# A change to a kernel

A Trainium2 kernel in raw Bass. Each change is traced through the code before it is run; then its result is given, and at the end why.

## The inputs

From the reference program:

~~~python
D_MODEL = 2048
BATCH = 1
SEQ = 512
DEPTH = 1
DEC_BATCH = 8
DEC_SEQ = 8
PAST_LEN = 512
PAGE_SIZE = 128
H_RET = 8
DK_RET = 128
DV_RET = 256
RET_CHUNK = 128
H_SB = 8
D_SB = 128
SB_BLOCK = 128
SB_BIAS_INIT = -8.0
ROPE_BASE = 10000.0
EPS_RMS = 1e-6
EPS_GN = 1e-5
W_RET_QK = H_RET * DK_RET
W_RET_V = H_RET * DV_RET
W_SB = H_SB * D_SB
SPLITS = (W_RET_QK, W_RET_QK, W_RET_V, W_RET_V, W_SB, W_SB, W_SB, W_SB, D_MODEL, D_MODEL)
IN_COLS = 2 * W_RET_QK + 2 * W_RET_V + 4 * W_SB + 2 * D_MODEL
kernel_name = 'retention_stickbreaking_gated_hybrid_step'
_drawn_inputs = setup_inputs
def setup_inputs(seed: int = 0) -> dict:
    key = jax.random.key(seed)
    ks = jax.random.split(key, 14)
    n_pages = PAST_LEN // PAGE_SIZE
    n_used = DEC_BATCH * n_pages
    n_pool = n_used + n_used // 4
    f32 = jnp.float32
    x_prompt = jax.random.normal(ks[0], (BATCH, SEQ, D_MODEL), f32)
    x_sample = jax.random.normal(ks[1], (DEC_BATCH, DEC_SEQ, D_MODEL), f32)
    state_ret = 0.5 * jax.random.normal(ks[2], (DEPTH, DEC_BATCH, H_RET, DK_RET, DV_RET), f32)
    cache_sb_k = jax.random.normal(ks[3], (DEPTH, n_pool, PAGE_SIZE, H_SB, D_SB), f32)
    cache_sb_v = jax.random.normal(ks[4], (DEPTH, n_pool, PAGE_SIZE, H_SB, D_SB), f32)
    page_table = jax.random.permutation(ks[5], n_pool)[:n_used].reshape(DEC_BATCH, n_pages).astype(jnp.int32)
    norm_gain = 1.0 + 0.01 * jax.random.normal(ks[6], (DEPTH, D_MODEL), f32)
    w_in = jax.random.normal(ks[7], (DEPTH, D_MODEL, IN_COLS), f32) * D_MODEL ** -0.5
    sb_bias = SB_BIAS_INIT + 0.1 * jax.random.normal(ks[13], (DEPTH, H_SB), f32)
    ret_gn_gain = 1.0 + 0.01 * jax.random.normal(ks[8], (DEPTH, W_RET_V), f32)
    w_ret_proj = jax.random.normal(ks[9], (DEPTH, W_RET_V, D_MODEL), f32) * W_RET_V ** -0.5
    w_sb_proj = jax.random.normal(ks[10], (DEPTH, W_SB, D_MODEL), f32) * W_SB ** -0.5
    w_out = jax.random.normal(ks[11], (DEPTH, D_MODEL, D_MODEL), f32) * D_MODEL ** -0.5
    final_norm_gain = 1.0 + 0.01 * jax.random.normal(ks[12], (D_MODEL,), f32)
    return {'x_prompt': x_prompt, 'x_sample': x_sample, 'state_ret': state_ret,
            'cache_sb_k': cache_sb_k, 'cache_sb_v': cache_sb_v, 'page_table': page_table,
            'norm_gain': norm_gain, 'w_in': w_in, 'sb_bias': sb_bias, 'ret_gn_gain': ret_gn_gain,
            'w_ret_proj': w_ret_proj, 'w_sb_proj': w_sb_proj, 'w_out': w_out,
            'final_norm_gain': final_norm_gain}
def setup_inputs(seed=0):
    import zlib
    import numpy as np
    out = dict(_drawn_inputs(seed))
    spreads = {}
    factors = {'cache_sb_k': 8.0,
     'cache_sb_v': 8.0,
     'norm_gain': 3.785,
     'sb_bias': 8.0,
     'ret_gn_gain': 8.0,
     'w_sb_proj': 8.0,
     'final_norm_gain': 5.807}
    for name, (base, spread) in spreads.items():
        noise = np.random.default_rng([zlib.crc32(name.encode()), seed]).standard_normal(out[name].shape)
        drawn = base * np.exp(spread * noise) if base else spread * noise
        out[name] = __import__('jax').numpy.asarray(drawn.astype(out[name].dtype))
    for name, factor in factors.items():
        out[name] = (out[name] * factor).astype(out[name].dtype)
    return out
~~~

## The kernel

This version passes the check below. Parts that the changes do not touch are left out, as marked.

~~~python
from contextlib import ExitStack
import numpy as np
import concourse.bass as bass
from concourse import mybir
F32 = mybir.dt.float32
F32R = mybir.dt.float32r
I32 = mybir.dt.int32
ALU = mybir.AluOpType
ACT = mybir.ActivationFunctionType
P = 128
D_MODEL = 2048
SEQ = 512
NB, TS = 8, 8
NS = NB * TS
T = SEQ + NS
# ... lines 16 to 18 left out
DV = 256
PAGES = 4
KT = D_MODEL // P
QK = 4
# ... lines 23 to 30 left out
ZS0, ZN0, ZW = 1280, 1536, 1600
# ... lines 32 to 38 left out
    return out | {"acc_act0": act0, "acc_act1": act1, "acc_dve0": dve0, "acc_dve1": dve1,
                  "acc_read0": act0 + dve0, "acc_read1": act1 + dve1} | more
PER_SB = {k: 2 * v for k, v in _PAIR.items()} | dict(
    z_act0=6, z_act1=1, z_act2=1, z_act3=5, z_dve1=5, z_dve2=5, z_dve3=4, z_read0=6, z_read1=6, z_read2=6, z_read3=9,
    qs=1, zq_ready=2, o_ev=1, lh_done=4, ll_done=3, w_ln=4, l_raw=3, l_ready=3, x_raw=3, x_ready=3, a_ready=4,
    kn=2, vn=2, s_masked=2, ls_low=1, k_out=32, v_out=32, br=1, b_out=16, gate_raw=1, ln_made=1, sig_made=1,
# ... lines 45 to 51 stand in the diff
class Tally:
    def __init__(self, eng, sems):
        self.eng, self.sems, self.n, self.loop = eng, sems, {}, None
    def value(self, name):
        n = self.n.get(name, 0)
        if self.loop is None:
            return n
        i, first, each, _ = self.loop
        return i * each.get(name, 0) + (n - first * each.get(name, 0))
    def take(self, name, k=1):
        self.n[name] = self.n.get(name, 0) + k
        self.eng.wait_ge(self.sems[name], self.value(name))
    def room(self, name, k=1):
        v = self.value(name)
        if not (isinstance(v, int) and v <= 0):
            self.eng.wait_ge(self.sems[name], v)
        self.n[name] = self.n.get(name, 0) + k
# ... lines 69 to 78 left out
    def enter(self, i, first, each):
        self.loop = (i, first, each, dict(self.n))
    def leave(self, turns):
        _, _, each, before = self.loop
        for name, n in self.n.items():
            one = n - before.get(name, 0)
            assert one == (each.get(name, 0) if one else 0), (name, one, each.get(name, 0))
            self.n[name] = before.get(name, 0) + one * turns
        self.loop = None
def build(nc, x_prompt, x_sample, state_ret, cache_k, cache_v, page_table, norm_gain, w_in, sb_bias, gn_gain,
# ... lines 89 to 91 left out
    with ctx:
# ... lines 93 to 96 left out
        S = {n: ctx.enter_context(nc.semaphore(n)) for n in names}
# ... lines 98 to 105 left out
        XH, _ = sb("XH", [P, KT, T], F32R)
        XL, _ = sb("XL", [P, KT, T], F32R)
        t_at = top[0]
        TH, tl_at = sb("TH", [P, 3, 8, HALF], F32R)
        TL, _ = sb("TL", [P, 3, 8, HALF], F32R)
        raw_at = top[0]
        RAW, _ = sb("RAW", [P, 5, 8, P])
        HI, _ = sb("HI", [P, 3, 8, P], F32R)
        LO, _ = sb("LO", [P, 3, 8, P], F32R)
        IDENT, _ = sb("IDENT", [P, P])
        SBB, _ = sb("SBB", [P, H])
        BIAS, _ = sb("BIAS", [P, 1])
        PT, _ = sb("PT", [1, NB * PAGES], I32)
        SSQ, _ = sb("SSQ", [P, 8])
        RSTD, _ = sb("RSTD", [P, 8])
        ws = top[0]
        XN, _ = sb("XN", [P, 5, D_MODEL], at=t_at)
        JUNK, _ = sb("JUNK", [P, D_MODEL], at=raw_at + 2 * 4096)
        QK_, at = sb("QK_", [P, 2, T], at=ws)
        VG, at = sb("VG", [P, 2, T], at=at)
        KN, _ = sb("KN", [P, 5, P], at=at)
        GS_T, _ = sb("GS_T", [P, 2, T], at=at)
        LH, at = sb("LH", [P, ZS0], F32R, at=at)
        NGB, _ = sb("NGB", [P, D_MODEL], at=at)
        RLR, _ = sb("RLR", [P, 8, T], at=at)
        RLB, _ = sb("RLB", [P, 8, T], F32R, at=at)
        KV, at = sb("KV", [P, NB, 4 * P], at=at)
        UO, _ = sb("UO", [P, 2, P], at=at)
        OV, _ = sb("OV", [P, 2, P], at=at)
        ZQ, at = sb("ZQ", [P, 4 * P], at=at)
        RHB, _ = sb("RHB", [P, 8, T], F32R, at=at)
        T1R, _ = sb("T1R", [P, 8, HALF], at=at)
        NGR, _ = sb("NGR", [1, D_MODEL], at=at)
        ZZ, at = sb("ZZ", [P, ZW + 24], at=at)
        LO_, _ = sb("LO_", [P, ZS0], F32R, at=at)
        LL, at = sb("LL", [P, ZW], at=at)
        VN, at = sb("VN", [P, 5, P], at=at)
        QS, at = sb("QS", [P, NS + 24], at=at)
        MATSR, at = sb("MATSR", [P, 2, P], F32R, at=at)
        GG, at = sb("GG", [P, T], at=at)
        KEEP, at = sb("KEEP", [P, 2, NS], at=at)
# ... lines 147 to 149 left out
        TLR, _ = sb("TLR", [P, 3, 8, HALF], at=tl_at)
# ... lines 151 to 155 left out
        RTT, _ = sb("RTT", [P, 2, T], at=at)
# ... lines 157 to 162 left out
        RVT, _ = sb("RVT", [P, 2, T], at=at)
# ... lines 164 to 168 left out
        KD, _ = sb("KD", [P, 4, P], at=at)
        VREP, _ = sb("VREP", [P, 2, 2, 4, 4, TS], at=at)
        VHI, _ = sb("VHI", [P, 2, DV], F32R, at=at + 2048)
        VALL, _ = sb("VALL", [P, 2, DV], at=at + 4096)
# ... lines 173 to 175 left out
        KREP, _ = sb("KREP", [P, 2, 4, 4, TS], at=at)
        KOP, at = sb("KOP", [P, 2, P], F32R, at=at)
        VOP, at = sb("VOP", [P, 2, DV], F32R, at=at)
# ... lines 179 to 202 left out
        GT, _ = sb("GT", [P, 2, T], at=t_at + 50688)
# ... lines 204 to 207 left out
        Z = [ctx.enter_context(nc.psum_tensor(f"Z{s}", [P, 512], F32)) for s in range(4)]
        def acc(s):
            return ACC[s][:, :, 0:HALF]
        def one(ap):
            return ap.rearrange("p (o n) -> p o n", o=1)
# ... lines 213 to 218 left out
        def x_part(kh, th, low=False):
# ... lines 220 to 227 left out
        def _(sp):
            t = Tally(sp, S)
            rot = [0]
            def weights(w, col, half):
                s = rot[0] % 2
                rot[0] += 1
                t.room(f"raw_free{s}")
                src = w[half * 1024:(half + 1) * 1024, bass.ds(col, P)].rearrange("(k p) n -> p k n", p=P)
                sp.dma_start(RAW[:, s], src).then_inc(S[f"raw_in{s}"], 16)
# ... lines 237 to 283 left out
            def pair(w, c1, c2):
                upper_blocks(w, c1, c2)
                lower_blocks(w, c1, c2)
# ... lines 287 to 467 left out
            weights(w_ret[0], 0, 0)
            t.past("lo_made", 6)
            weights(w_ret[0], 0, 1)
            t.skip("lo_made", 7)
            gates_out(d_gr, 12, RQK, 0)
# ... lines 473 to 496 stand in the diff
            block_of(w_out[0], P, 0, 3, "a21_in")
            couple(6)
            block_of(w_out[0], P, 1, 4, "a22_early")
            couple(7)
            def residual(c):
# ... lines 502 to 515 left out
            for k in range(1, 8):
                upper_blocks(w_out[0], 2 * k * P, (2 * k + 1) * P)
                if k == 1:
                    sp.wait_ge(S["lows_made"], 23)
                    sp.wait_ge(S["mg_used"], KT)
# ... lines 521 to 543 left out
        def _(pe):
# ... lines 545 to 605 left out
            for g in range(4):
                t.room(f"z_read{g}")
                pe.matmul(Z[g][:, :], VN[0:1, 0, :], NGR[0:1, g * 512:(g + 1) * 512], start=True, stop=True)\
                    .then_inc(S[f"z_dve{g}"], 1)
# ... lines 610 to 613 left out
            OPER = [(x_part(0, 0), x_part(0, 0, True)), (TH[:, 0], TL[:, 0]), (TH[:, 1], TL[:, 1]),
# ... lines 615 to 644 left out
            def pair(after, oper=OPER, hook=None):
                for n in range(7):
                    product(n, oper, hook)
                    after(n)
                t.skip("hi_made", 7)
                t.skip("lo_made", 7)
                t.skip("comb", 7)
                t.skip("p1_copied")
# ... lines 653 to 683 left out
            def sb_attention(q):
# ... lines 685 to 701 left out
                if q == 1:
# ... lines 703 to 707 left out
                    mm.then_inc(S["z_dve2"], 1)
                    t.room("z_read3")
                    t.settle()
                    transpose(Z[3][0:NS, P:2 * P], VG[:, 0, SEQ:T]).then_inc(S["z_dve3"], 1)
# ... lines 712 to 714 left out
                if q == 4:
# ... lines 716 to 719 left out
                    suffix(0, 0, [1, 2, 3]).then_inc(S["z_dve2"], 1)
                    group_back()
                if q == 5:
                    t.room("z_read2")
                    suffix(1, 0, [2, 3]).then_inc(S["z_dve2"], 1)
                if q == 6:
                    t.room("z_read2")
                    suffix(2, 0, [3])
                    suffix(3, 256, []).then_inc(S["z_dve2"], 1)
# ... lines 729 to 732 left out
                if q == 9:
                    t.take("a_ready", 3)
                    t.take("vn", 2)
                    t.room("z_read2")
                    for j, (o, n) in enumerate(BLK):
                        mm = pe.matmul(Z[2][:, SEQ - n:SEQ], VN[:, j, :], ZZ[:, o:o + n], start=j == 0, stop=j == 3)
                    mm.then_inc(S["z_dve2"], 1)
                if q == 9:
# ... lines 741 to 758 stand in the diff
                    t.room("z_read3")
                    for g in range(2):
                        for c in range(PAGES + 1):
                            for j in range(4):
                                b = 4 * g + j
                                if c == 0:
                                    t.take(f"v_in{b}", 64)
                                a0 = (ZS0 + c * NS if c < PAGES else ZN0) + b * TS
                                mm = pe.matmul(Z[3][32 * j:32 * j + 32, g * P:(g + 1) * P], ZZ[:, a0:a0 + 32],
                                               KV[:, b, c * P:(c + 1) * P] if c < PAGES else VN[:, 4, :],
                                               start=c == 0, stop=c == PAGES)
                    mm.then_inc(S["z_dve3"], 1)
                if q == 12:
                    t.take("o_ev")
                    t.room("z_read3")
                    for g in range(2):
                        mm = transpose(Z[3][:, g * P:(g + 1) * P], OV[:, g, :])
                    mm.then_inc(S["z_dve3"], 1)
            def new_keys():
# ... lines 778 to 780 left out
                mm.then_inc(S["z_act0"], 1)
                t.room("z_read1")
                t.settle()
                transpose(Z[1][0:NS, 0:P], QK_[:, 1, SEQ:T]).then_inc(S["z_dve1"], 1)
            def sb_head(first, new):
                for u in range(2):
                    def after(n):
# ... lines 788 to 796 left out
            def nothing(n):
# ... lines 798 to 825 left out
            def chunk_outputs(g):
# ... lines 827 to 836 left out
                mm.then_inc(S[f"z_dve{g}"], 1)
            def sample_rows(g):
                t.take("st_in0", 32)
                t.take("st_in1", 32)
                if g == 0:
                    t.take("km")
                    t.room("z_read3")
                out = Z[3][:, g * DV:(g + 1) * DV]
                for m in range(2):
                    pe.matmul(out, POP[:, m, g, :, :].rearrange("p b n -> p (b n)"), VOP[:, m, :], start=m == 0, stop=False)
                for j in range(4):
                    b = 4 * g + j
                    mm = pe.matmul(out[32 * j:32 * j + 32, :], QM[:, b * TS:b * TS + 32], ST[:, j // 2, j % 2, :],
# ... lines 850 to 861 stand in the diff
                t.room(f"z_read{g}")
                for c in range(4):
                    mm = transpose(Z[g][:, c * P:(c + 1) * P], ON[:, c, g * P:(g + 1) * P])
                mm.then_inc(S[f"z_dve{g}"], 1)
            def ret_attention(n):
                if n in (1, 2):
# ... lines 868 to 875 stand in the diff
                    t.take("on", 2)
                    t.room("z_read3")
                    t.settle()
                    for q in range(4):
                        mm = transpose(Z[3][:, q * P:(q + 1) * P], ON[:, 4 + q // 2, q % 2 * P:(q % 2 + 1) * P])
                    mm.then_inc(S["z_dve3"], 1)
            def values_by_token():
                t.past("comb", 0)
                for g, z in ((0, 2), (1, 1)):
                    t.room(f"z_read{z}")
# ... lines 886 to 888 left out
            def sample_values():
# ... lines 890 to 895 left out
                mm.then_inc(S["z_act0"], 1)
            def query_key():
# ... lines 898 to 902 left out
                mm.then_inc(S["z_dve0"], 1)
# ... lines 904 to 906 left out
                mm.then_inc(S["z_act1"], 1)
# ... lines 908 to 916 left out
                mm.then_inc(S["z_dve3"], 1)
            def chunk_states():
                t.take("kd")
                t.take("rvn", 2)
                for z, cc in ((1, (0, 1)), (2, (2, 3))):
# ... lines 922 to 925 left out
                    mm.then_inc(S[f"z_dve{z}"], 1)
# ... lines 927 to 935 left out
            def head(attend):
                for u in range(3):
                    def after(n):
# ... lines 939 to 969 left out
            def back(k, src):
# ... lines 971 to 974 left out
                mm.then_inc(S[f"z_dve{k}"], 1)
                t.room(f"z_read{2 + k}")
                t.settle()
                transpose(Z[2 + k][0:NS, 0:P], src[:, k, SEQ:T]).then_inc(S[f"z_dve{2 + k}"], 1)
# ... lines 979 to 991 left out
            for p in range(1, 7):
                def after(n):
# ... lines 994 to 1037 left out
        def _(act):
# ... lines 1039 to 1077 left out
            def hi(n, first=False, pos=None):
# ... lines 1079 to 1092 left out
                act.activation(HI[:, SLOT[pos]], RAW[:, SRC[n]], ACT.Copy).then_inc(S["hi_made"], 1)
            def pair(dst, ready, after, first=False, made=0):
                for n in range(7):
                    if n >= made:
                        hi(n, first)
                    if n == 3:
                        ready()
                        t.past("prod", 1)
                        act.activation(dst[:, 0, 0:HALF], BANK[0], ACT.Copy).then_inc(S["p1_copied"], 1)
                    after(n)
                t.skip("prod", 7)
                t.skip("sum_made", 4)
                t.skip("comb", 7)
# ... lines 1106 to 1120 left out
            def evacuate(s, dst):
                t.take(f"acc_act{s}")
                act.activation(two(dst), acc(s), ACT.Copy).then_inc(S["h0_ev"], 1)
                act.drain().then_inc(S[f"acc_read{s}"], 1)
            def softplus(lo, hi_, parts):
# ... lines 1126 to 1129 left out
                act.activation(LL[:, lo:hi_], LL[:, lo:hi_], ACT.Ln, bias=1.0).then_inc(S["w_ln"], parts)
            def even_keys(b):
                t.take("z_act0")
                act.activation(KV[:, b, :], Z[0][:, :], ACT.Copy).then_inc(S["z_read0"], 1)
            def query_logits(copy):
                t.take("z_act3")
                act.activation(ZQ[:, :], Z[3][:, :], ACT.Copy).then_inc(S["zq_ready"], 1)
                act.drain().then_inc(S["z_read3"], 1)
            def logits_back(g):
# ... lines 1139 to 1143 left out
                act.drain().then_inc(S["z_read3"], 1)
            def weights_of(j):
                o, n = SEG[j]
                t.take("x_ready")
                act.activation(ZZ[:, o:o + n], ZZ[:, o:o + n], ACT.Exp).then_inc(S["a_ready"], 1)
            def sb_attention(n, a):
                if n == 2:
                    act.activation(BIAS[:, 0:1], SBB[:, bass.ds(a, 1)], ACT.Copy)
                    act.drain()
                    for g, (o, m) in enumerate(SEG):
                        t.take(f"z_act{g}")
                        act.activation(ZZ[:, o:o + m], Z[g][:, 0:m], ACT.Identity, scale=SCALE, bias=BIAS[:, 0:1])
                        act.drain().then_inc(S[f"z_read{g}"], 1)
# ... lines 1157 to 1159 left out
                    act.activation(QS[:, 0:NS], QK_[:, 0, SEQ:T], ACT.Copy).then_inc(S["qs"], 1)
                    act.drain().then_inc(S["z_read3"], 1)
# ... lines 1162 to 1164 left out
                if n == 4:
                    even_keys(2)
                    t.take("k_out", 32)
                    for o, m in SEG:
                        t.take("l_ready")
                        act.activation(LH[:, o:o + m], LL[:, o:o + m], ACT.Copy).then_inc(S["lh_done"], 1)
                if n == 5:
                    query_logits(0)
                    t.past("comb", 0)
                    t.room("b_out", 16)
# ... lines 1175 to 1182 left out
                if n == 7:
                    even_keys(6)
                    weights_of(0)
                if n == 8:
                    query_logits(1)
                    weights_of(1)
# ... lines 1189 to 1198 stand in the diff
                    act.activation(ZZ[0:NS, ZN0:ZW], ZZ[0:NS, ZN0:ZW], ACT.Exp).then_inc(S["a_ready"], 1)
            def new_keys():
                t.take("z_act0")
                act.activation(KN[:, 0:4, :], Z[0][:, :].rearrange("p (n d) -> p n d", n=4), ACT.Copy)\
                    .then_inc(S["kn"], 1)
                act.drain().then_inc(S["z_read0"], 1)
            def x_high(to, raw, k):
                act.wait_ge(S["t_raw"], k)
# ... lines 1207 to 1215 stand in the diff
                        sb_attention(7 * u + n, a)
                        if new and 7 * u + n == 10:
# ... lines 1218 to 1224 stand in the diff
                if q == 7:
                    x_high(TH[:, 1], TLR[:, 1], 2)
                    evacuate(1, QK_[:, 1, :])
                if q == 8:
                    x_high(TH[:, 0], TLR[:, 0], 3)
                if q == 10:
# ... lines 1231 to 1253 left out
            def branch_high(k):
                act.activation(RHB[:, k:k + 2, :], RLR[:, k:k + 2, :], ACT.Copy).then_inc(S["rh_done"], 1)
# ... lines 1256 to 1272 left out
            for k in range(16):
# ... lines 1274 to 1285 left out
                act.activation(two(MO[:, s, :]), acc(s), ACT.Copy).then_inc(S["m_ready"], 1)
                act.drain().then_inc(S[f"acc_read{s}"], 1)
            def rstd(lo, hi_):
# ... lines 1289 to 1294 left out
                for c in range(lo, hi_):
                    act.activation(NM5[:, c:c + 1], NM5[:, c:c + 1], ACT.Copy, scale=RS5[:, c:c + 1])
                act.drain()
            def apply_norm(lo, hi_, g):
                rstd(lo, hi_)
                for c in range(lo, hi_):
                    act.activation(ON[:, c, :], Z[g][:, (c - lo) * DV:(c - lo + 1) * DV], ACT.Identity,
                                   scale=RS5[:, c:c + 1], bias=NM5[:, c:c + 1]).then_inc(S["on"], 1)
                act.drain().then_inc(S[f"z_read{g}"], 1)
            def ret_attention(n, a):
                if n == 4:
                    apply_norm(0, 2, 0)
                if n == 5:
                    apply_norm(2, 4, 1)
                if n == 13:
                    apply_norm(4, 6, 3)
# ... lines 1311 to 1323 stand in the diff
                        rows = RVT[:, g, SEQ:T].rearrange("p (b m c n) -> p m b c n", b=4, m=2, c=1)
                        for m in range(2):
                            act.activation(VREP[:, g, m, :, :, :], rows[:, m].broadcast_to([P, 4, 4, TS]), ACT.Copy)
                    rows = RQK[:, 1, SEQ:T].rearrange("p (b m c n) -> p m b c n", b=4, m=2, c=1)
                    for m in range(2):
                        ins = act.activation(KREP[:, m, :, :, :], rows[:, m].broadcast_to([P, 4, 4, TS]), ACT.Copy)
                    ins.then_inc(S["swapped"], 1)
                if n == 17:
                    for g, z in ((0, 2), (1, 1)):
                        t.take(f"z_act{z}")
                        act.activation(RVN[:, 0:4, g * P:(g + 1) * P], Z[z][:, :].rearrange("p (n d) -> p n d", n=4),
                                       ACT.Copy).then_inc(S["rvn"], 1)
                        act.drain().then_inc(S[f"z_read{z}"], 1)
# ... lines 1337 to 1340 left out
                    act.activation(VALL[:, :, :], rows, ACT.Copy, scale=TAB[:, T_MV:T_MV + 1]).then_inc(S["ks_made"], 1)
                    act.drain().then_inc(S["z_read0"], 1)
                if n == 19:
# ... lines 1344 to 1346 left out
                    act.drain().then_inc(S["z_read1"], 1)
            def head(a):
                for u, dst in enumerate((RQK, RVT, RG)):
# ... lines 1350 to 1358 left out
                    def after(n):
# ... lines 1360 to 1369 left out
            for k in range(3, 8):
# ... lines 1371 to 1377 left out
                def after(n):
# ... lines 1379 to 1386 left out
            for u in range(8):
# ... lines 1388 to 1396 left out
                def after(n):
# ... lines 1398 to 1404 left out
            def r_high(k):
                act.activation(XH[:, k:k + 2, :], RRAW[:, k:k + 2, :], ACT.Copy).then_inc(S["rh_done"], 1)
# ... lines 1407 to 1476 left out
            for p in range(7):
                def after(n):
# ... lines 1479 to 1504 left out
        def _(dve):
            t = Tally(dve, S)
            splits = [0]
            def split():
# ... lines 1509 to 1512 left out
                part = slice(s % 2 * QK, (s % 2 + 1) * QK)
# ... lines 1514 to 1522 left out
            def scale_half(a):
                dve.wait_ge(S["rs0"], 1)
                part = slice(a * 1024, (a + 1) * 1024)
# ... lines 1526 to 1555 left out
            def finish(dst):
# ... lines 1557 to 1559 left out
                dve.tensor_tensor(dst[:, 0, HALF:T], dst[:, 0, HALF:T], BANK[3], ALU.add).then_inc(S["comb"], 1)
                dve.drain()
            def sums(early=False):
# ... lines 1563 to 1573 left out
                dve.tensor_tensor(RAW[:, 2], RAW[:, 4], RAW[:, 2], ALU.add).then_inc(S["sum_made"], 1)
            def pair(dst, last, after, made=0):
                if made == 0:
                    lo(0)
                    sums()
                if last is not None:
                    finish(last)
                after(0)
                if made < 3:
                    lo(1)
                after(1)
                if made < 3:
                    lo(2)
                t.take("a12_in", 16)
                dve.tensor_tensor(RAW[:, 4], RAW[:, 1], RAW[:, 4], ALU.subtract).then_inc(S["sum_made"], 1)
                after(2)
                if made < 4:
                    lo(3)
                t.take("p1_copied")
                t.past("prod", 2)
                dve.tensor_tensor(dst[:, 0, HALF:T], dst[:, 0, 0:HALF], BANK[1], ALU.add).then_inc(S["comb"], 1)
                dve.drain()
                after(3)
                lo(4)
                t.past("prod", 3)
                dve.tensor_tensor(dst[:, 1, 0:HALF], dst[:, 0, HALF:T], BANK[2], ALU.add).then_inc(S["comb"], 1)
                dve.drain()
                after(4)
                lo(5)
                t.past("prod", 4)
                dve.tensor_tensor(dst[:, 1, HALF:T], dst[:, 1, 0:HALF], BANK[3], ALU.add).then_inc(S["comb"], 1)
                dve.tensor_tensor(dst[:, 0, HALF:T], dst[:, 0, HALF:T], BANK[3], ALU.add).then_inc(S["comb"], 1)
                after(5)
                lo(6)
                t.past("prod", 5)
                dve.tensor_tensor(dst[:, 0, 0:HALF], dst[:, 0, 0:HALF], BANK[0], ALU.add).then_inc(S["comb"], 1)
                after(6)
                t.skip("hi_made", 7)
                t.skip("prod", 7)
# ... lines 1613 to 1626 left out
            def x_low(to, raw, high):
                t.take("rh_done")
                dve.tensor_tensor(to, raw, high.bitcast(F32), ALU.subtract).then_inc(S["lows_made"], 1)
            def odd_keys(b):
                t.take("z_dve1")
                dve.tensor_copy(KV[:, b, :], Z[1][:, :]).then_inc(S["z_read1"], 1)
# ... lines 1633 to 1636 left out
            def low(dst, src, hi):
                t.take("rh_done")
                dve.tensor_tensor(dst, src, hi.bitcast(F32), ALU.subtract)
            def less_later(j):
                o, n = SEG[j]
                t.take("z_dve2")
                dve.tensor_tensor(ZZ[:, o:o + n], ZZ[:, o:o + n], Z[2][:, 0:n], ALU.subtract).then_inc(S["x_raw"], 1)
                dve.drain().then_inc(S["z_read2"], 1)
            def new_values():
# ... lines 1646 to 1648 left out
                dve.drain().then_inc(S["z_read2"], 1)
                t.take("z_dve3")
                dve.tensor_copy(VN[0:NS, 4, :], Z[3][0:NS, P:2 * P]).then_inc(S["vn"], 1)
                dve.drain().then_inc(S["z_read3"], 1)
            def new_keys():
                t.take("z_dve1")
                dve.tensor_copy(KN[0:NS, 4, :], Z[1][0:NS, 0:P]).then_inc(S["kn"], 1)
                dve.drain().then_inc(S["z_read1"], 1)
            def sb_attention(n):
# ... lines 1658 to 1668 left out
                    less_later(1)
                if n == 7:
                    t.take("ln_made")
                    dve.scalar_tensor_tensor(GG[:, :], VG[:, 1, :], 0.0, GG[:, :], ALU.min, ALU.subtract)\
                        .then_inc(S["gate_raw"], 1)
                if n == 8:
# ... lines 1675 to 1695 stand in the diff
                    t.take("z_dve2")
                    dve.tensor_tensor(GG[:, 0:SEQ], Z[2][:, :], GG[:, 0:SEQ], ALU.mult)
                    dve.drain().then_inc(S["z_read2"], 1)
                if n == 12:
                    t.take("z_dve3")
                    dve.tensor_copy(OV[:, :, :], Z[3][:, 0:256].rearrange("p (g d) -> p g d", g=2))\
                        .then_inc(S["o_ev"], 1)
                    dve.drain().then_inc(S["z_read3"], 1)
                if n == 13:
                    t.take("z_dve3")
                    by_sample = "p (b t) -> p b t"
                    dve.tensor_tensor(GG[:, SEQ:T].rearrange(by_sample, b=NB),
                                      Z[3][:, 0:256].rearrange("p (b s) -> p b s", b=NB)[:, :, 0:TS],
                                      GG[:, SEQ:T].rearrange(by_sample, b=NB), ALU.mult).then_inc(S["br"], 1)
                    dve.drain().then_inc(S["z_read3"], 1)
            def sb_head(new, first=False):
                for u, dst in enumerate((QK_, VG)):
                    def after(n):
# ... lines 1714 to 1751 left out
            dve.memset(ZZ[:, ZN0:ZW + 24], 0.0).then_inc(S["zz_set"], 1)
# ... lines 1753 to 1792 left out
            def prompt_states():
# ... lines 1794 to 1798 left out
                dve.drain().then_inc(S["z_read1"], 1)
                t.take("z_dve2")
                dve.scalar_tensor_tensor(SP_[:, 2, :], SP_[:, 1, :], TAB[:, T_GC:T_GC + 1], Z[2][:, 0:DV],
                                         ALU.mult, ALU.add)
                dve.drain()
                dve.scalar_tensor_tensor(SP_[:, 3, :], SP_[:, 2, :], TAB[:, T_GC:T_GC + 1], Z[2][:, DV:2 * DV],
                                         ALU.mult, ALU.add).then_inc(S["s_ready"], 1)
                dve.drain().then_inc(S["z_read2"], 1)
            def normalise(lo_, hi_, zb):
                for c in range(lo_, hi_):
                    dve.bn_stats(STAT[:, c, :], zb[:, (c - lo_) * DV:(c - lo_ + 1) * DV])
                dve.drain()
                for c in range(lo_, hi_):
                    ins = dve.bn_aggr(MV[:, c, :], STAT[:, c, :])
# ... lines 1813 to 1823 stand in the diff
                t.take(f"z_dve{g}")
                dve.tensor_tensor(RT[:, g, 0:SEQ], Z[g][:, :], RG[:, g, 0:SEQ], ALU.mult)
                dve.drain().then_inc(S[f"z_read{g}"], 1)
            def gated_samples():
                t.take("z_dve3")
                for g in range(2):
# ... lines 1830 to 1833 left out
                    ins = dve.tensor_tensor(RT[:, g, SEQ:T].rearrange(groups, k=4, t=TS), by_token,
                                            RG[:, g, SEQ:T].rearrange(groups, k=4, t=TS), ALU.mult)
                ins.then_inc(S["r_ready"], 1)
                dve.drain().then_inc(S["z_read3"], 1)
            def ret_attention(n):
                if n == 0:
                    prompt_states()
                if n == 3:
                    t.take("z_dve0")
                    normalise(0, 2, Z[0])
# ... lines 1844 to 1860 stand in the diff
                if n == 20:
                    t.take("r_out", 16)
            def rotary(part):
                if part == 0:
                    t.take("swapped")
                    t.skip("swapped")
                    dve.tensor_tensor(RTT[:, :, :], RTT[:, :, :], one(RCS[:, 1, :]).broadcast_to([P, 2, T]), ALU.mult)
                if part == 1:
                    dve.tensor_tensor(RQK[:, :, :], RQK[:, :, :], one(RCS[:, 0, :]).broadcast_to([P, 2, T]), ALU.mult)
                    dve.drain()
                if part == 2:
                    dve.tensor_tensor(RQK[:, :, :], RQK[:, :, :], RTT[:, :, :], ALU.add).then_inc(S["rot"], 1)
            def ret_new(n):
                if n in (10, 11, 12):
                    rotary(n - 10)
                if n == 19:
# ... lines 1877 to 1881 left out
                    dve.drain().then_inc(S["z_read0"], 1)
# ... lines 1883 to 1888 left out
                    dve.drain().then_inc(S["z_read3"], 1)
# ... lines 1890 to 1903 left out
            def head(a):
                for u, dst in enumerate((RQK, RVT, RG)):
                    def after(n):
# ... lines 1907 to 1914 left out
            for k in range(3, 8):
                def after(n):
# ... lines 1917 to 1928 left out
            for u in range(8):
                def after(n):
# ... lines 1931 to 1964 left out
            def operand(j, i):
                if j == 2:
                    ins = dve.tensor_tensor(raw(2, i), quarter_of(0, 1), quarter_of(0, 0), ALU.subtract)
                if j == 0:
                    ins = dve.tensor_tensor(raw(0, i), quarter_of(1, 1), raw(2, i), ALU.subtract)
                if j == 1:
                    ins = dve.tensor_tensor(raw(1, i), quarter_of(1, 1), quarter_of(0, 1), ALU.subtract)
                if j == 3:
                    ins = dve.tensor_tensor(raw(3, i), quarter_of(1, 0), raw(0, i), ALU.subtract)
                ins.then_inc(S["t_made"], 1)
# ... lines 1975 to 2035 left out
            def add(c, s):
# ... lines 2037 to 2045 left out
            def weigh(k, lo_, hi_):
# ... lines 2047 to 2051 left out
                ins = dve.tensor_tensor(cols, cols, one(F2[:, k % 2, :]).broadcast_to([P, m - lo_, 2 * P]), ALU.mult)
                if hi_ == 5:
                    cols = HH[0:NS, 4, 2 * k * P:2 * (k + 1) * P]
                    ins = dve.tensor_tensor(cols, cols, F2[0:NS, k % 2, :], ALU.mult)
# ... lines 2056 to 2058 left out
            for p in range(7):
                def after(n):
# ... lines 2061 to 2130 left out
        def _(pool):
# ... lines 2132 to 2136 left out
            def mask(buf, fill, raw, ready, g):
                t.take(raw)
                t.settle()
                for o in ((0,), (512,), (896, 1152))[g]:
                    ins = causal(buf, o, fill)
# ... lines 2142 to 2205 left out
        to, at = np.arange(32) // TS, np.arange(32) % TS
# ... lines 2207 to 2235 left out
~~~

## The check

Each version is built for the chip and then run in the instruction-level simulator with its race detector on. The run must end, and the outputs must be finite and agree with the reference within bounds. A version can fail by a data race, a semaphore race, a deadlock, NaN or inf, wrong values, a read of memory that it has not written, or a refusal by the build. The simulator fills memory that was never written with NaN and refuses most reads of bytes that still belong to an earlier tile.

## Change 1, to the kernel above

~~~diff
--- before.py
+++ after.py
@@ -45,7 +45,7 @@
     **{f"k_in{b}": 64 for b in range(8)}, **{f"v_in{b}": 64 for b in range(8)})
 PER_PSB = per(4, act0=2, act1=2, m_ready=4, m_out0=32, m_out1=32)
 PER_RET = {k: 3 * v for k, v in _PAIR.items()} | dict(
-    z_act0=1, z_dve0=3, z_dve1=3, z_act1=2, z_dve2=5, z_act2=1, z_dve3=3, z_read0=4, z_read1=5, z_read2=6, z_read3=3, stat=3,
+    z_act0=1, z_dve0=5, z_dve1=3, z_act1=2, z_dve2=3, z_act2=1, z_dve3=3, z_read0=6, z_read1=5, z_read2=4, z_read3=3, stat=3,
     on=6, kd=1, qd=1, p_ready=1, km=1, s_ready=1, st_in0=64, st_in1=64, st_new=4, st_out0=64, st_out1=64, r_ready=1, r_out=16,
     rvn=2, rot=1, tab_in=16, tab_used=1, gain_in=16, gain_used=1, s_out=16, gate_raw=1, ln_made=1, sig_made=1, ks_made=1, swapped=2)
 PER_C = per(4, dve0=1, dve1=1, mg_in0=48, mg_in1=48, mg_used=2, t_ready=2, rh_done=2, merged=2, t_made=4)
@@ -473,24 +473,31 @@
             def merge_in(c, s):
                 for k, src in enumerate((d_gr, d_gs, d_m)):
                     sp.dma_start(MGI[:, s, k, :], src[c]).then_inc(S[f"mg_in{s}"], 16)
+            def merges(i):
+                for k in range(2):
+                    t.take("mg_used")
+                    merge_in(i + 8 * k, k)
             weights(w_ret[0], 8 * P, 0)
             sp.wait_ge(S["g_out0"], 16 * 8)
             merge_in(0, 0)
             weights(w_ret[0], 8 * P, 1)
+            weights(w_ret[0], P, 0)
             gates_out(d_gr, 14, RG, 1)
             sp.wait_ge(S["g_out1"], 16 * 8)
             merge_in(8, 1)
+            weights(w_ret[0], P, 1)
+            weights(w_ret[0], 9 * P, 0)
+            weights(w_ret[0], 9 * P, 1)
+            merges(1)
             def couple(i):
                 for k in range(2):
                     weights(w_ret[0], (i + 8 * k) * P, 0)
                     weights(w_ret[0], (i + 8 * k) * P, 1)
-                for k in range(2):
-                    t.take("mg_used")
-                    merge_in(i + 8 * k, k)
-            with sp.Fori(1, 4) as i:
-                t.enter(i, 1, PER_C)
+                merges(i)
+            with sp.Fori(2, 4) as i:
+                t.enter(i, 2, PER_C)
                 couple(i)
-                t.leave(3)
+                t.leave(2)
             couple(4)
             block_of(w_out[0], 0, 0, 2, "a11_in")
             couple(5)
@@ -741,18 +748,9 @@
                     t.take("ls_low")
                     t.skip("lh_done")
                     t.room("z_read3")
-                    for low in range(2):
-                        part = LO_[:, low * 320:(low + 1) * 320]
-                        pe.matmul(Z[3][:, 0:256], MATSR[:, 0, :], part[:, 0:256], start=low == 0, stop=False)
-                        for c in (3, 2, 1):
-                            pe.matmul(Z[3][:, 0:c * NS].rearrange("p (o n) -> p o n", o=c), MATSR[:, 1, :],
-                                      one(part[:, c * NS:(c + 1) * NS]).broadcast_to([P, c, NS]), start=False, stop=False)
-                        pe.matmul(Z[3][:, 0:256].rearrange("p (o n) -> p o n", o=4), MATSR[0:NS, 1, :],
-                                  one(part[0:NS, 256:320]).broadcast_to([NS, 4, NS]), start=False, stop=low == 1)
-                    for low in range(2):
-                        part = LO_[:, low * 320:(low + 1) * 320]
-                        mm = pe.matmul(Z[3][0:NS, 256:256 + NS], MATSR[0:NS, 0, 0:NS], part[0:NS, 256:320],
-                                       start=low == 0, stop=low == 1)
+                    for m, part in ((0, 0), (1, 0), (1, 512), (0, 512)):
+                        mm = pe.matmul(Z[3][:, 64 * m:320], MATSR[:, m, :], LO_[:, part + 192 * (1 - m):part + 512 - 256 * m],
+                                       start=m == 0 and part == 0, stop=m == 0 and part == 512)
                     mm.then_inc(S["z_dve3"], 1)
                 if q == 11:
                     t.take("a_ready")
@@ -850,12 +848,15 @@
                                    start=False, stop=True)
                 if g == 1:
                     mm.then_inc(S["z_dve3"], 1)
-            def sample_states(j):
+            def sample_states(g):
                 t.room("z_read2")
+                t.room("z_read0")
                 for k in range(2):
-                    mm = pe.matmul(Z[2][:, k * DV:(k + 1) * DV], KOP[32 * j:32 * j + 32, k, :],
-                                   VOP[32 * j:32 * j + 32, k, :], start=True, stop=True)
-                mm.then_inc(S["z_dve2"], 1)
+                    for j, z in ((2 * g, 2), (2 * g + 1, 0)):
+                        mm = pe.matmul(Z[z][:, k * DV:(k + 1) * DV], KOP[32 * j:32 * j + 32, k, :],
+                                       VOP[32 * j:32 * j + 32, k, :], start=True, stop=True)
+                        if k == 1:
+                            mm.then_inc(S[f"z_dve{z}"], 1)
             def normed_back(g):
                 if g == 0:
                     t.take("on", 4)
@@ -868,8 +869,8 @@
                     chunk_outputs(n - 1)
                 if n in (2, 10):
                     sample_rows(n // 10)
-                if n in (2, 4, 10, 11):
-                    sample_states({2: 0, 4: 1, 10: 2, 11: 3}[n])
+                if n in (4, 10):
+                    sample_states(n // 10)
                 if n in (6, 7):
                     normed_back(n - 6)
                 if n == 15:
@@ -1189,10 +1190,12 @@
                     t.take("gate_raw")
                     act.activation(GG[:, :], GG[:, :], ACT.Exp).then_inc(S["sig_made"], 1)
                 if n == 9:
-                    weights_of(2)
                     logits_back(1)
                     act.drain()
                     softplus(ZS0, ZW, 1)
+                    weights_of(2)
+                    t.take("s_masked")
+                    act.activation(LO_[:, 0:512], LL[:, 0:512], ACT.Copy).then_inc(S["lh_done"], 1)
                 if n == 11:
                     t.take("s_masked")
                     act.activation(ZZ[:, ZS0:ZN0], ZZ[:, ZS0:ZN0], ACT.Exp)
@@ -1207,9 +1210,6 @@
                 act.activation(to, raw, ACT.Copy).then_inc(S["rh_done"], 1)
             def nothing():
                 pass
-            def sample_high():
-                t.take("s_masked")
-                act.activation(LO_[:, 0:320], LL[:, ZS0:ZW], ACT.Copy).then_inc(S["lh_done"], 1)
             def sb_head(a, new, first=False):
                 for u, dst in enumerate((QK_, VG)):
                     def after(n):
@@ -1218,7 +1218,7 @@
                             new_keys()
                         if not new and u == 1:
                             gate_parts(n, QK_, GS_T, QK_)
-                    pair(dst, (nothing, sample_high)[u], after, first and u == 0, 1 if first and u == 0 else 0)
+                    pair(dst, nothing, after, first and u == 0, 1 if first and u == 0 else 0)
             for q in range(16):
                 if q == 3:
                     evacuate(0, QK_[:, 0, :])
@@ -1311,13 +1311,13 @@
                 if n == 18:
                     act.dma_start(d_r[bass.ds(2 * a, 2)].rearrange("c p n -> p c n"), RT[:, :, :]).then_inc(S["r_out"], 16)
             def ret_new(n):
-                if n == 8:
+                if n == 9:
                     t.past("comb", 0)
                     t.settle()
                     for a, b in ((0, 64), (64, 0)):
                         ins = act.activation(RTT[b:b + 64, :, :], RQK[a:a + 64, :, :], ACT.Copy)
                     ins.then_inc(S["swapped"], 1)
-                if n == 15:
+                if n == 16:
                     t.past("comb", 0)
                     t.take("rot")
                     for g in range(2):
@@ -1675,21 +1675,26 @@
                     less_later(2)
                 if n == 9:
                     t.take("w_ln")
-                    dve.scalar_tensor_tensor(LL[:, ZS0:ZW], ZZ[:, ZS0:ZW], 0.0, LL[:, ZS0:ZW], ALU.max, ALU.add)
+                    dve.scalar_tensor_tensor(LL[:, 256:512], ZZ[:, ZS0:ZN0], 0.0, LL[:, ZS0:ZN0], ALU.max, ALU.add)
+                    dve.scalar_tensor_tensor(LL[:, 192:256], ZZ[:, ZN0:ZW], 0.0, LL[:, ZN0:ZW], ALU.max, ALU.add)
                     dve.drain()
-                    dve.tensor_tensor(LL[0:NS, ZN0:ZW], LL[0:NS, ZN0:ZW], KEEP[0:NS, 0, :], ALU.mult)\
-                        .then_inc(S["s_masked"], 1)
+                    dve.tensor_tensor(LL[:, 192:256], LL[:, 192:256], KEEP[:, 0, :], ALU.mult)
+                    for c in (2, 1, 0):
+                        dve.drain()
+                        ins = dve.tensor_tensor(LL[:, c * NS:(c + 1) * NS], LL[:, 320 + c * NS:320 + (c + 1) * NS],
+                                                LL[:, (c + 1) * NS:(c + 2) * NS], ALU.add)
+                    ins.then_inc(S["s_masked"], 1)
                     t.take("sig_made")
                     dve.tensor_tensor(GG[:, :], GG[:, :], VG[:, 1, :], ALU.mult)
                     dve.drain()
                     t.skip("lh_done", 3)
                     t.take("lh_done")
-                    dve.tensor_tensor(LO_[:, 320:640], LL[:, ZS0:ZW], LO_[:, 0:320].bitcast(F32), ALU.subtract)\
+                    dve.tensor_tensor(LO_[:, 512:1024], LL[:, 0:512], LO_[:, 0:512].bitcast(F32), ALU.subtract)\
                         .then_inc(S["ls_low"], 1)
                 if n == 10:
                     t.take("z_dve3")
-                    dve.tensor_tensor(ZZ[:, ZS0:ZN0], ZZ[:, ZS0:ZN0], Z[3][:, 0:256], ALU.subtract)
-                    dve.tensor_tensor(ZZ[0:NS, ZN0:ZW], ZZ[0:NS, ZN0:ZW], Z[3][0:NS, 256:256 + NS], ALU.subtract)
+                    dve.tensor_tensor(ZZ[:, ZS0:ZN0], ZZ[:, ZS0:ZN0], Z[3][:, 64:320], ALU.subtract)
+                    dve.tensor_tensor(ZZ[0:NS, ZN0:ZW], ZZ[0:NS, ZN0:ZW], Z[3][0:NS, 0:NS], ALU.subtract)
                     dve.drain().then_inc(S["z_read3"], 1)
                     dve.tensor_tensor(ZZ[0:NS, ZN0:ZW], ZZ[0:NS, ZN0:ZW], KEEP[0:NS, 1, :], ALU.min)\
                         .then_inc(S["s_masked"], 1)
@@ -1813,11 +1818,12 @@
                 ins.then_inc(S["stat"], 1)
             def sample_state(j):
                 s = j % 2
-                t.take("z_dve2")
+                z = 2 - 2 * s
+                t.take(f"z_dve{z}")
                 dve.scalar_tensor_tensor(ST[:, s, :, :], ST[:, s, :, :], TAB[:, T_G8:T_G8 + 1],
-                                         Z[2][:, :].rearrange("p (k e) -> p k e", k=2), ALU.mult, ALU.add)\
+                                         Z[z][:, :].rearrange("p (k e) -> p k e", k=2), ALU.mult, ALU.add)\
                     .then_inc(S["st_new"], 1)
-                dve.drain().then_inc(S["z_read2"], 1)
+                dve.drain().then_inc(S[f"z_read{z}"], 1)
                 if j == 3:
                     dve.drain().then_inc(S["tab_used"], 1)
             def gated(g):
@@ -1844,17 +1850,15 @@
                 if n == 4:
                     t.take("z_dve1")
                     normalise(2, 4, Z[1])
+                if n == 5:
                     sample_state(0)
-                if n == 6:
                     sample_state(1)
                 if n in (8, 9):
                     gated(n - 8)
-                if n == 11:
-                    sample_state(2)
                 if n == 12:
                     t.take("z_dve3")
                     normalise(4, 6, Z[3])
-                if n == 13:
+                    sample_state(2)
                     sample_state(3)
                 if n == 16:
                     gated_samples()
~~~

### Trace

1. The hunks, in order.
- `PER_RET`: `z_dve0` 3 to 5, `z_dve2` 5 to 3, `z_read0` 4 to 6, `z_read2` 6 to 4.
- SP: `merges(i)` is split out of `couple`. Couple 1 is peeled, with `weights(w_ret[0], P, 0)` placed before `gates_out(d_gr, 14, RG, 1)`. The loop becomes `Fori(2, 4)`.
- PE: the sample suffix sums become four matmuls into `Z[3][:, 0:320]` from `LO_[:, 0:1024]`.
- PE: `sample_states(g)` uses banks Z2 and Z0 at n = 4 and 10.
- ACT: at n = 9 `weights_of(2)` follows `softplus`, and the high copy `LO_[:, 0:512]` from `LL[:, 0:512]` replaces `sample_high`.
- ACT: `ret_new` moves from 8 to 9 and from 15 to 16.
- DVE: n = 9 builds `LL[:, 0:512]` and writes the low part to `LO_[:, 512:1024]`; n = 10 reads `Z[3]` at new columns.
- DVE: `sample_state` alternates Z2 and Z0, at n = 5 and 12.

2. Retention counts. `sample_states` runs twice, each time giving one `z_dve2` and one `z_dve0`. Four old `z_dve2` increments become two of each, so 5 to 3 and 3 to 5 agree. Reads follow: `z_read2` 6 to 4, `z_read0` 4 to 6. In order, Z0 is used by chunk outputs, states(0), `normed_back(0)`, states(1), and then the new head's work. DVE takes `z_dve0` at n = 3, 5, 8 and 12, the same order. The counts close.

3. Can PE at n = 4 wait for ever on `z_read0`? It needs `apply_norm(0, 2, 0)` on ACT at n = 4, which needs DVE's statistics at n = 3. Neither printed part needs PE's states at n = 4. At n = 10 it needs `sample_state(0)` for Z2 and `gated(0)` at n = 8 for Z0. No cycle appears.

4. Row tiles and banks. For g = 0, j = 0 goes to Z2 and j = 1 to Z0; for g = 1, j = 2 to Z2 and j = 3 to Z0. The Trainium skill's PSUM page says TensorE writes from different row tiles into one bank can collide. Here each bank gets one row tile per call, and `room` for both banks precedes the next call. `ST` is updated by DVE only after a take of `z_dve2` or `z_dve0`, whose matmuls follow `sample_rows` on PE. The `ST` read is therefore closed.

5. `KREP` shares its start with `KOP`, since `KREP, _` leaves `at` unchanged. ACT writes it at n = 16 of the new head after `t.past("comb", 0)`. DVE's states at n = 12 precede that comb, and they took the PE semaphores after the reads of KOP. The later position only adds time. The swap at n = 9 still precedes `rotary(0)`, which takes `swapped` at n = 10.

6. SP loop arithmetic. After the peeled `merges(1)`, `mg_used` has n = 2. In the loop with first 2, the first take gives 2·2 + (3 − 4) = 3 and the second 4. For i = 3 they give 5 and 6. `leave(2)` leaves n = 6, as three trips did. Four weight loads per couple keep the `rot` parity. Only `weights(P, 0)` passes in front of the gate store and `merge_in(8, 1)`; it needs the slot of `(8P, 0)` consumed. `merge_in(0, 0)` is already issued. The consumer lines are left out and nothing printed makes that consumption need the moved store.

7. Algebra of the suffix matmuls. DVE puts pages 0 to 3 in `LL[256:512]` and the new keys in 192:256. Then c = 2 gives 128:192 = 448:512 + 192:256, c = 1 gives 64:128 = 384:448 + 128:192, and c = 0 gives 0:64 = 320:384 + 64:128. For m = 0, PE reads 192:512 (320 columns) into 0:320; for m = 1 it reads 0:256 into 64:320. The first matmul covers all 320 columns with `start`. The reads at `Z[3][:, 64:320]` and `Z[3][0:NS, 0:NS]` fit. The sums are the old ones.

8. Do rows 64 to 127 of the new columns matter? They now enter a K = 128 matmul. ZZ is set to zero there by the memset, and softplus covers all rows. The factor is `KEEP[:, 0, :]` over all rows, where only 0:NS was read before. Its fill is left out, so this cannot be settled here.

9. Is writing `LL[:, 0:512]` at n = 9 a race with the prompt suffix reads? PE's last ones at q = 6 give `z_dve2`, which `less_later(2)` takes at DVE n = 8, before the write. Closed.

10. ACT n = 9 waits. `softplus` gives `w_ln`, DVE n = 9 gives `s_masked`, ACT then gives `lh_done` 4, and DVE gives `ls_low`. `sig_made` comes from ACT earlier. PE's q = 9 take of `a_ready` needs `weights_of(2)`, now behind `logits_back(1)`; its producer lies in left-out lines. PE's printed text puts those lines before q = 9, so a cycle is not shown.

11. Where do the high bytes go? The allocations read `LO_, _ = sb("LO_", [P, ZS0], F32R, at=at)` and then `LL, at = sb("LL", [P, ZW], at=at)`. The first result's end is dropped, so both start at the same byte. `LO_[:, 0:512]` and `LL[:, 0:512]` are the same 2048 bytes per partition. The old code read `LL[:, 1280:1600]` and wrote `LO_[:, 0:320]`, which are disjoint.

12. Now ACT copies `LL[:, 0:512]` onto itself as F32R. DVE then computes `LL[:, 0:512]` − `LO_[:, 0:512].bitcast(F32)`: both inputs name the same rounded bytes, so every element of `LO_[:, 512:1024]` is exactly 0. Does another buffer keep the exact values? `LL[:, ZS0:ZW]` does, but nothing reads it for this. The low half of the split is lost for the sample rows.

13. Size. `cache_sb_k` is times 8 and `norm_gain` is 3.785, so cached logits spread by about 30 around −64. A dominant key has a logit of about 10, and its exponent is z minus a sum that includes its own softplus. The rounding of a value near 10 to the shorter F32R mantissa stays in the exponent and becomes a relative weight error of perhaps 1e-3. `cache_sb_v` and `w_sb_proj` are times 8, so this branch carries much of the output. The Trainium skill does not say F32R's precision, and the bounds are not printed; the kernel splits its operands into high and low throughout, which suggests they are tight.

14. Weighing. Counts, banks and sync close on the printed lines. The zero low part is certain on every schedule and gives finite, less exact sample outputs. The unseen fill of KEEP is a smaller doubt. The forecast is wrong values, with a real chance that the bounds absorb the error.

Verdict before the run: it gives wrong values (chance of passing: 33 in 100).

### Result

The version read memory that it had not written, or went out of bounds.

~~~text
RuntimeError: Attempt to read data for sbuf tensor LL_81 (id: 38) accessed memory that's potentially conflicting with
  - LO__80 (line 104, 
~~~

## Trying a fix

Steps 11 and 12 name the fault: the refused tensor LL_81 is `LL`, and LO__80, in the cut message, is `LO_`. Moving the exact block to columns 1024:1536 clears `LO_[:, 0:1024]`; pages stay in place, and new keys precede them.

~~~diff
--- before.py
+++ after.py
@@ -1196,5 +1196,5 @@
                     weights_of(2)
                     t.take("s_masked")
-                    act.activation(LO_[:, 0:512], LL[:, 0:512], ACT.Copy).then_inc(S["lh_done"], 1)
+                    act.activation(LO_[:, 0:512], LL[:, 1024:1536], ACT.Copy).then_inc(S["lh_done"], 1)
                 if n == 11:
                     t.take("s_masked")
@@ -1676,9 +1676,9 @@
                 if n == 9:
                     t.take("w_ln")
-                    dve.scalar_tensor_tensor(LL[:, 256:512], ZZ[:, ZS0:ZN0], 0.0, LL[:, ZS0:ZN0], ALU.max, ALU.add)
-                    dve.scalar_tensor_tensor(LL[:, 192:256], ZZ[:, ZN0:ZW], 0.0, LL[:, ZN0:ZW], ALU.max, ALU.add)
+                    dve.scalar_tensor_tensor(LL[:, ZS0:ZN0], ZZ[:, ZS0:ZN0], 0.0, LL[:, ZS0:ZN0], ALU.max, ALU.add)
+                    dve.scalar_tensor_tensor(LL[:, 1216:1280], ZZ[:, ZN0:ZW], 0.0, LL[:, ZN0:ZW], ALU.max, ALU.add)
                     dve.drain()
-                    dve.tensor_tensor(LL[:, 192:256], LL[:, 192:256], KEEP[:, 0, :], ALU.mult)
-                    for c in (2, 1, 0):
+                    dve.tensor_tensor(LL[:, 1216:1280], LL[:, 1216:1280], KEEP[:, 0, :], ALU.mult)
+                    for c in (16 + 2, 16 + 1, 16):
                         dve.drain()
                         ins = dve.tensor_tensor(LL[:, c * NS:(c + 1) * NS], LL[:, 320 + c * NS:320 + (c + 1) * NS],
@@ -1690,5 +1690,5 @@
                     t.skip("lh_done", 3)
                     t.take("lh_done")
-                    dve.tensor_tensor(LO_[:, 512:1024], LL[:, 0:512], LO_[:, 0:512].bitcast(F32), ALU.subtract)\
+                    dve.tensor_tensor(LO_[:, 512:1024], LL[:, 1024:1536], LO_[:, 0:512].bitcast(F32), ALU.subtract)\
                         .then_inc(S["ls_low"], 1)
                 if n == 10:
~~~

High, low and exact blocks now occupy columns 0:512, 512:1024 and 1024:1536, so neither split write destroys an exact value. With c at 18, 17 and 16 the sums fill 1024:1216 in the old order. Prompt lows at 1024:1280 are overwritten only after `less_later(2)` took PE's last suffix. No count or allocation changes. The unseen fill of KEEP on rows 64 to 127 remains the chief doubt, so a pass is likely. Chance of passing: 83 in 100.

The patched version passed the check.

The pass confirms that separate columns for the exact block end the refusal; the patched version was not run on a chip. It cures the fault: the low part is now taken from values that the high copy leaves intact. No wait is added and no part of the change is given up. Giving `LL` a start beyond `LO_` would also part the bytes, at a cost in space; it was not run, and the printed lines do not show that the space is free. No single hunk was tested alone.

## Why change 1 failed

The deciding rule is the check's own: most reads are refused where the bytes were last written under another tensor's name. A chip has no such refusal, but by the code the exact values are gone: a rounding copy makes the difference zero and the low term is lost (not run). Whether that exceeds the bounds is unsettled. Before the change, the source columns lay beyond the 1280 columns of `LO_`.

The trace in hindsight. Steps 11 and 12 reached the cause. Step 14 went wrong in ranking it as "finite, less exact sample outputs", which assumed that the subtraction would run. The order was already traced, a write through `LO_` and then a read named `LL`, and the check refuses that read before any comparison of values. The cut message gives the two tensors and not the instruction; by the printed order the read is DVE's subtraction.

Step 12 also erred in saying that `LL[:, ZS0:ZW]` keeps the exact values: in the failing version it holds only the logarithm term, while DVE writes the full sums to `LL[:, 0:512]` alone.

Step 13 spent its effort on size: the "logit of about 10" and "perhaps 1e-3" are estimates that the printed lines do not establish, and they were not needed.

Step 8 left the rows of `KEEP` from 64 on open. The patched version keeps that multiplication and the 128-row matmuls, so this was no fault in the simulator. The recounts in steps 2, 6 and 7 agree with the code.

To carry over. Where two tensors are placed on the same bytes and a change moves the columns that they use, follow each byte by the name that last wrote it. The check refuses most reads under the other name before values are compared, even if the arithmetic would stay finite. By this rule sharing bytes is allowed as long as each byte read was last written under the reading tensor's own name, as in the patched version.
